# A change to a kernel

A Trainium2 kernel in raw Bass. Each change is traced through the code before it is run; then its result is given, and at the end why.

## The inputs

From the reference program:

~~~python
D_MODEL = 1024
BATCH = 1
SEQ = 256
DEPTH = 1
MIX_WIDTH = D_MODEL
MOBA_HEAD_DIM = 64
MOBA_WIDTH = MIX_WIDTH // 2
MOBA_HEADS = MOBA_WIDTH // MOBA_HEAD_DIM
MOBA_BLOCK = 256
MOBA_TOPK = 3
MOBA_Q_CHUNK = 64
GDN_HEAD_DIM = 128
GDN_WIDTH = MIX_WIDTH - MOBA_WIDTH
GDN_HEADS = GDN_WIDTH // GDN_HEAD_DIM
GDN_CONV = 4
GDN_CHUNK = 64
N_GROUPS = 4
EXPERTS_PER_GROUP = 8
EXPERT_TOPK = 2
EXPERT_FF = D_MODEL // 4
RMS_EPS = 1e-6
IN_SPLITS = (MOBA_WIDTH, MOBA_WIDTH, MOBA_WIDTH, 3 * GDN_WIDTH, GDN_WIDTH, GDN_HEADS, GDN_HEADS)
IN_PROJ_WIDTH = 3 * MOBA_WIDTH + 4 * GDN_WIDTH + 2 * GDN_HEADS
GRID_W = 64
CTX_LEN = 256
HEAD_DIM = 64
A_HEADS = 8
A_KV_HEADS = 2
A_WINDOW = 128
A_BLOCK = 128
B_HEADS = 8
NA_MAX_KH = 8
NA_KW = 16
NA_ROW_BLOCK = 2
A_WIDTH = A_HEADS * HEAD_DIM
A_KV_WIDTH = A_KV_HEADS * HEAD_DIM
B_WIDTH = B_HEADS * HEAD_DIM
MIX_WIDTH_2 = A_WIDTH + B_WIDTH
IN_COLS = A_WIDTH + 2 * A_KV_WIDTH + 3 * B_WIDTH
N_MOD = 6
ROPE_BASE = 10000.0
EPS = 1e-6
def setup_inputs(seed=0):
    out = dict(first_inputs(seed))
    for name, value in second_inputs(seed + 1).items():
        if name != "x":
            out[name + "_2"] = value
    return out
def setup_inputs(seed=0):
    import zlib
    import numpy as np
    out = dict(_drawn_inputs(seed))
    spreads = {}
    factors = {'gdn_norm': 3.549,
     'final_norm': 2.919,
     'b_mod_2': 3.455,
     'norm1_g_2': 6.725,
     'qn_a_2': 8.0,
     'kn_a_2': 8.0,
     'sink_a_2': 8.0,
     'qn_b_2': 8.0,
     'kn_b_2': 8.0,
     'rpb_b_2': 25.646,
     'on_a_2': 13.955,
     'on_b_2': 19.901,
     'norm2_g_2': 3.933}
    for name, (base, spread) in spreads.items():
        noise = np.random.default_rng([zlib.crc32(name.encode()), seed]).standard_normal(out[name].shape)
        drawn = base * np.exp(spread * noise) if base else spread * noise
        out[name] = __import__('jax').numpy.asarray(drawn.astype(out[name].dtype))
    for name, factor in factors.items():
        out[name] = (out[name] * factor).astype(out[name].dtype)
    return out
~~~

## The kernel

This version passes the check below. Parts that the changes do not touch are left out, as marked.

~~~python
from contextlib import ExitStack
import concourse.bass as bass
import numpy as np
from concourse import mybir
F32 = mybir.dt.float32
F32R = mybir.dt.float32r
I32 = mybir.dt.int32
ALU = mybir.AluOpType
ACT = mybir.ActivationFunctionType
AX = mybir.AxisListType.X
P = 128
T = 256
NB = T // P
D = 1024
KD = D // P
# ... lines 16 to 41 left out
def constants():
    cols, at = [], {}
    def put(name, a):
        full = np.zeros((P, a.shape[1]), np.float32)
        full[:a.shape[0]] = a
        at[name] = (sum(c.shape[1] for c in cols), a.shape[1])
# ... lines 48 to 85 left out
    return np.ascontiguousarray(np.concatenate(cols, 1).astype(np.float32)), at
# ... lines 87 to 93 left out
def two_blocks(nc, consts, where, i, out):
    with ExitStack() as ctx:
        def sb(name, shape, dt=F32):
            return ctx.enter_context(nc.sbuf_tensor(name, shape, dt))
        def sem(name):
            return ctx.enter_context(nc.semaphore(name))
# ... lines 100 to 106 left out
        with ExitStack() as place:
            for name, first, shape in (("hidden_parts", 2048, [P, 2, 2, 512]), ("unit_parts0", 8192, [P, 2, SLOT]),
                                       ("unit_parts1", 13824, [P, 2, SLOT]), ("column_parts", 17920, [P, 2, KD, T]),
                                       ("unit_parts2", 22016, [P, 2, SLOT])):
                if first > end:
                    place.enter_context(nc.sbuf_tensor(f"before_{name}", [P, first - end], F32))
                parts[name] = place.enter_context(nc.sbuf_tensor(name, shape, F32R))
                end = first + int(np.prod(shape[1:]))
        hid_parts, col_parts = parts["hidden_parts"], parts["column_parts"]
# ... lines 116 to 142 left out
        X, Y = ar(14372, NB, GH, P), ar(15396, NB, GH, P)
# ... lines 144 to 177 left out
        t0, t1 = ar(12800, 512), ar(13312, 512)
        fhid, fsg = ar(6144, 2, 512), ar(7168, 2, 512)
        tabs = ar(13824, 4, NB, HD)
        grows = ar(17444, NB, 512)
        PSV = [ctx.enter_context(nc.psum_tensor(f"psv{n}", [P, 512], F32)) for n in range(3)]
        PSA = [ctx.enter_context(nc.psum_tensor(f"psa{n}", [P, 512], F32)) for n in range(3)]
        PSX = [ctx.enter_context(nc.psum_tensor(f"psx{n}", [P, 512], F32)) for n in range(2)]
        rpb_pad = nc.dram_tensor("rpb_pad", (BH, 1024), F32, kind="Internal").ap()
        s_ident, s_const, s_gain, s_gate, s_rows, s_small, s_wr = map(sem, ("s_ident", "s_const", "s_gain", "s_gate", "s_rows", "s_small", "s_wr"))
        s_x = [sem(f"s_x{b}") for b in range(NB)]
        s_ctx, s_fin_bc, s_ffn_bc, s_out = map(sem, ("s_ctx", "s_fin_bc", "s_ffn_bc", "s_out"))
        s_pad0, s_pad1, s_pad2, s_bias_rows, bias_done = map(sem, ("s_pad0", "s_pad1", "s_pad2", "s_bias_rows", "bias_done"))
        v_ready, v_free, a_ready, a_free = map(sem, ("v_ready", "v_free", "a_ready", "a_free"))
        mod_ready, mod_copied = sem("mod_ready"), sem("mod_copied")
        power_req, power_done, dve_chain, act_chain = map(sem, ("power_req", "power_done", "dve_chain", "act_chain"))
        moe_unit_used, moe_onehots_picked = sem("moe_unit_used"), sem("moe_onehots_picked")
        unit_landed = [sem(f"unit_landed{n}") for n in range(NS)]
        expert_landed = [sem(f"expert_landed{n}") for n in range(MU)]
        unit2_landed = [sem(f"unit2_landed{n}") for n in range(NS)]
        squares_done, rows_normed, pad_done, silu_done, conv_done, qk_squares_done, qk_normed = map(
            sem, ("squares_done", "rows_normed", "pad_done", "silu_done", "conv_done", "qk_squares_done", "qk_normed"))
        log_decay_done, decay_rows_done, decay_exp_done, decay_arg_done, decay_done, csil_ready, csil_done, softplus_req, softplus_done = map(
            sem, ("log_decay_done", "decay_rows_done", "decay_exp_done", "decay_arg_done", "decay_done", "csil_ready", "csil_done", "softplus_req",
                  "softplus_done"))
        inverse_started, level_masked, moba_values_done, moba_values_copied = map(sem, ("inverse_started", "level_masked", "moba_values_done", "moba_values_copied"))
        moba_max_done, moba_exp_done, moba_probs_done, delta_out_done, first_block_done, attention_added = map(
            sem, ("moba_max_done", "moba_exp_done", "moba_probs_done", "delta_out_done", "first_block_done", "attention_added"))
        route_exp_req, route_exp_done, chosen_done, trips_ready = map(
            sem, ("route_exp_req", "route_exp_done", "chosen_done", "trips_ready"))
        moe_onehots_done, moe_tokens_ready, moe_tokens_copied, moe_scatter_ready, moe_scatter_copied, moe_gate_up_done, moe_silu_done, moe_hidden_done, moe_hidden_turned, moe_hidden_copied, moe_down_done, moe_down_copied, moe_sums_ready, moe_sums_added = map(
            sem, ("moe_onehots_done", "moe_tokens_ready", "moe_tokens_copied", "moe_scatter_ready", "moe_scatter_copied", "moe_gate_up_done", "moe_silu_done", "moe_hidden_done", "moe_hidden_turned", "moe_hidden_copied", "moe_down_done",
                  "moe_down_copied", "moe_sums_ready", "moe_sums_added"))
        scores2_done, exps2_done, turned2_done, probs2_copied, heads_squared = map(sem, ("scores2_done", "exps2_done", "turned2_done", "probs2_copied", "heads_squared"))
# ... lines 211 to 216 stand in the diff
        rstd = col[:, 4:6]
        gab = col[:, 8:24].rearrange("p (b n) -> p b n", b=NB)
        beta = col[:, 24:32].rearrange("p (b n) -> p b n", b=NB)
        gl = col[:, 32:40].rearrange("p (b n) -> p b n", b=NB)
        Gc = col[:, 40:48].rearrange("p (b n) -> p b n", b=NB)
        gam = col[:, 48:56].rearrange("p (b n) -> p b n", b=NB)
        bgam = col[:, 56:60]
        nbeta = col[:, 60:68].rearrange("p (b n) -> p b n", b=NB)
        kd_arg, kd = col[:, 68:72], col[:, 72:76]
        gt = col[:, 76:100].rearrange("p (n b k) -> p n b k", n=3, b=NB)
        alog = col[:, 100:104]
        mmax = col[:, 104:108]
        msum = col[:, 108:112]
        minv = col[:, 112:116]
        ssg = col[:, 116:124]
        rsg = col[:, 132:140]
        nm2 = col[:, 144:176]
        rs2 = col[:, 176:208]
        den = col[:, 208:240]
        ssn = col[:, 240:304]
        rsn = col[:, 368:432]
        mxt = col[:, 432:434]
        ss5, rs5 = col[:, 440:444], col[:, 448:452]
        trips_i = sb("trips", [P, 2], I32)
        def slot_of(n):
            return ring[:, n % NS, :]
        pre = []
        def unit512(lst, w, c0, ncols=512):
            kk = SLOT // ncols
            for k0 in range(0, KD, kk):
                lst.append((ncols, w[k0 * P:(k0 + kk) * P, c0:c0 + ncols].rearrange("(k p) n -> p k n", p=P)))
        w_in = i["w_in"].rearrange("l d n -> (l d) n")
        w_mod = i["w_mod_2"].rearrange("l d n -> (l d) n")
# ... lines 250 to 266 left out
        def mod_bank(n):
            return PSX[n % 2]
# ... lines 269 to 273 left out
        def load_expert_unit(sp, n, e0):
# ... lines 275 to 279 left out
            else:
                half, fc = divmod(n - KD, 2)
                src = w_down[bass.ds(e0, EPG), fc * P:(fc + 1) * P, half * 512:half * 512 + 512]
                sp.dma_start(v, src.rearrange("e p d -> p e d")).then_inc(expert_landed[n], 32)
        post = []
        w_out2 = i["w_out_2"].rearrange("l d n -> (l d) n")
        wg2 = i["w_gate_2"].rearrange("l d n -> (l d) n")
        wu2 = i["w_up_2"].rearrange("l d n -> (l d) n")
        wd2 = i["w_down_2"].rearrange("l d n -> (l d) n")
        unit512(post, w_in2, 1792)
        unit512(post, w_in2, 512, 256)
        for c0 in (0, 1280, 768, 1792):
            unit512(post, w_in2, c0)
        for n in range(2):
            unit512(post, w_out2, n * 512)
        FP = FFN // 256
        for n in range(FP):
            unit512(post, wg2, n * 256, 256)
            unit512(post, wu2, n * 256, 256)
            post.append((D, wd2[n * 256:(n + 1) * 256, :].rearrange("(k p) n -> p k n", p=P)))
        def slot_view(n, ncols, src):
            k = src.shape[1]
            return ring[:, n % NS, 0:k * ncols].rearrange("p (k n) -> p k n", k=k)
        def value_trips(eng):
            return eng.value_load(trips_i[0:1, 1:2], min_val=PASSES, max_val=PASSES * ROUNDS)
        tiles2 = [(b, kind, h) for b in range(NB) for kind in range(2)
                  for h in ((0, 4, 1, 5, 2, 6, 3, 7) if kind == 0 else range(8))]
        SB, TB = (PSA[0], PSA[1], PSA[2], PSV[2]), (PSV[0], PSV[1])
        NT = len(tiles2)
        def stat(n):
            b, kind, h = tiles2[n]
            return kind * 16 + b * 8 + h
        mlp = [(0, 0), (1, 0)]
        for n in range(FP):
# ... lines 314 to 320 stand in the diff
        at = {}
        freed, freed2 = [], []
        @block.tensor
        def _(pe):
            def split_product(o, l, r, first, last):
                pe.matmul(o, l[0], r[0], start=first, stop=False)
                pe.matmul(o, l[1], r[0], start=False, stop=False)
                return pe.matmul(o, l[0], r[1], start=False, stop=last)
            nv = na = nu = 0
            def v_bank():
                nonlocal nv
                nv += 1
                if nv > 3:
                    pe.wait_ge(v_free, nv - 3)
                return PSV[(nv - 1) % 3]
            def a_bank():
                nonlocal na
                na += 1
                if na > 3:
                    pe.wait_ge(a_free, na - 3)
                return PSA[(na - 1) % 3]
            def unit(k=1):
                nonlocal nu
                got = []
                for _ in range(k):
                    pe.wait_ge(unit_landed[nu % NS], 16 * (nu // NS + 1))
                    ncols, src = pre[nu]
                    got.append(slot_view(nu, ncols, src))
                    nu += 1
                return got
            ident = c("ident")
            def turn(src):
                for kp in range(KD // 2):
                    bank = v_bank() if kp % 2 == 0 else a_bank()
# ... lines 355 to 404 left out
            def mod_sums(n):
# ... lines 406 to 414 left out
                at["mod", n] = nv
# ... lines 416 to 464 left out
            for b in range(NB):
# ... lines 466 to 470 left out
                at["BT"] = nv
# ... lines 472 to 476 left out
            def level_w(n):
# ... lines 478 to 488 left out
                at["W", n] = nv
# ... lines 490 to 513 left out
            def moba_turn(h):
# ... lines 515 to 519 left out
                at["E", h] = nv
                return nv
            def moba_values(h, p_at):
# ... lines 523 to 526 left out
                elif h % 2 == 0:
                    pe.wait_ge(moba_values_copied, h // 2)
                bank = PSX[0]
# ... lines 530 to 576 left out
            at["Y"] = nv
# ... lines 578 to 601 left out
            at["x1"] = nv
            def ctx_cols(n, units, ncols, blocks=range(NB)):
                for b in blocks:
# ... lines 605 to 610 left out
                    at["ctx", n, b] = na
# ... lines 612 to 646 left out
            mXT, mCT, mG, mHT, mY, mSc = PSA[0:2], PSV[0], PSV[1], PSV[2], (PSA[2], PSX[0]), (PSX[1], PSV[0])
            for ahead in (moe_gate_up_done, moe_scatter_ready, moe_sums_ready):
                pe.sem_inc(ahead, 1)
            with pe.Fori(0, trips) as t:
# ... lines 651 to 674 left out
                for fc in range(2):
                    mm = pe.transpose(mHT[:, fc * P:(fc + 1) * P], hid[:, fc * P:(fc + 1) * P], ident)
# ... lines 677 to 679 left out
                for half in range(2):
                    for fc in range(2):
                        n = KD + 2 * half + fc
                        pe.wait_ge(expert_landed[n], 32 * t + 32)
                        w = mview(n).rearrange("p (e n) -> p e n", e=EPG)
                        for e in range(EPG):
                            mm = pe.matmul(mY[half][32 * e:32 * e + 32, :], hidT[:, fc * P + 32 * e:fc * P + 32 * e + 32],
                                           w[:, e, :], start=(fc == 0), stop=(fc == 1))
                        mm.then_inc(moe_unit_used if fc == 0 else moe_down_done, 1)
# ... lines 689 to 717 left out
            for n, (k, ncols) in enumerate(((1, 256), (2, 512), (2, 512), (2, 512), (2, 512))):
                cols2(hTx, [unit2(nu2 + m) for m in range(k)], ncols)
                for b in range(NB):
                    at["proj2", n, b] = na - NB + 1 + b
# ... lines 722 to 780 left out
            def values2(n):
# ... lines 782 to 785 left out
                bank = PSX[n // 8 % 2]
# ... lines 787 to 807 left out
                    bank = take()
                    for kk in range(4):
                        mm = pe.transpose(bank[:, kk * P:(kk + 1) * P], src[:, b, (k0 + kk) * P:(k0 + kk + 1) * P], ident)
                    mm.then_inc(ready, 1)
            out_units = [unit2(nu2 + m) for m in range(4)]
            nu2 += 4
            def project_out(b, half):
                bank = v_bank()
                for k in range(KD):
                    mm = pe.matmul(bank[:], oT[:, k, b * P:(b + 1) * P], out_units[2 * half + k // 4][:, k % 4, :],
                                   start=(k == 0), stop=(k == KD - 1))
                mm.then_inc(v_ready, 1)
            pe.wait_ge(rows_normed, 5)
            turn_block(onat, 0)
            pe.wait_ge(v_free, nv)
            pe.wait_ge(a_free, na)
            project_out(0, 0)
            pe.wait_ge(rows_normed, 6)
            turn_block(onat, 1)
            o1_at = nv
            project_out(0, 1)
            pe.wait_ge(v_free, o1_at)
            pe.wait_ge(a_free, na)
            project_out(1, 0)
            freed2.extend([(v_ready, nv)] * 2)
            pe.wait_ge(rows_normed, 7)
            turn_block(hnx, 0)
            h0_at = nv
            at["h", 0] = na
            project_out(1, 1)
            freed2.extend([(v_ready, nv)] * 2)
            pe.wait_ge(v_free, h0_at)
            pe.wait_ge(a_free, na)
            pe.wait_ge(values2_copied, 4)
# ... lines 842 to 850 stand in the diff
                return [unit_parts[q % 3][:, m, :].rearrange("p (k n) -> p k n", k=2 if kind == 2 else KD)
# ... lines 852 to 878 stand in the diff
                    if b == 0:
                        pe.wait_ge(v_free, nv)
                        pe.wait_ge(a_free, na)
            def down(n):
                wd = mlp_unit(2, n)
                pe.wait_ge(mlp_hidden_done, n + 1)
                for b in range(NB):
                    for half in range(2):
                        for fc in range(2):
                            t_, c_ = fc * T + b * P, half * 512
                            mm = split_product(acc[2 * b + half][:], [hid_parts[:, n % 2, m, t_:t_ + P] for m in range(2)],
                                               [w_[:, fc, c_:c_ + 512] for w_ in wd],
                                               n == 0 and fc == 0, n == FP - 1 and fc == 1)
                        if n == FP - 1:
                            mm.then_inc(mlp_sum_done, 1)
                if n < FP - 1:
                    mm.then_inc(mlp_down_done, 1)
            for n in range(FP):
                freed2.extend([(lower_done, mlp.index((kind, n)) + 1) for kind in range(3)])
            up_first()
            for n in range(FP):
                if n + 1 < FP:
                    up(n + 1)
                down(n)
        @block.sync
        def _(sp):
            for b in range(NB):
                sp.dma_start(xres[:, b, :], i["x"][0, b * P:(b + 1) * P, :]).then_inc(s_x[b], 16)
            v = lambda name: i[name]
            def stream(first, end):
                for n in range(first, end):
                    ncols, src = pre[n]
                    if n >= NS:
                        sp.wait_ge(*freed[n - NS])
# ... lines 913 to 940 left out
            for n in (*range(NS - 2), *range(NS, MU), NS - 2, NS - 1):
                if n < NS:
                    sp.wait_ge(*freed[NPRE - NS + n])
                elif n == NS:
                    sp.wait_ge(v_free, at["x1"])
# ... lines 946 to 948 left out
            def expert_slot_free(n, t):
                if n == KD - 1:
                    sp.wait_ge(moe_gate_up_done, t + 1)
                elif n in (KD + 1, KD + 3):
# ... lines 953 to 978 left out
        def _(act):
            na = 0
            nch = 0
            def link(ins):
                nonlocal nch
                nch += 1
                ins.then_inc(act_chain, 1)
                act.wait_ge(act_chain, nch)
# ... lines 987 to 993 left out
            def squares(src, dst):
                for b in range(NB):
                    act.activation(dst[:, b, :], src[:, b, :], ACT.Square, accum_out=ss[:, b:b + 1]).then_inc(squares_done, 1)
            def turned(dst, scale=None, shift=None):
                for kp in (1, 3):
                    bank = a_take()
                    for kk in range(2):
                        k = 2 * kp + kk
                        b_ = bank[:, kk * T:(kk + 1) * T]
                        if scale is None:
                            ins = act.activation(dst[:, k, :], b_, ACT.Copy)
                        elif shift is None:
                            ins = act.activation(dst[:, k, :], b_, ACT.Copy, scale=scale[:, k:k + 1])
                        else:
                            ins = act.activation(dst[:, k, :], b_, ACT.Identity, scale=scale[:, k:k + 1],
# ... lines 1009 to 1018 left out
            act.activation(csil[:, :, 0], vc[:, ROWS["c"]:ROWS["c"] + KD], ACT.Silu)
            act.activation(csil[:, :, 1], vc[:, ROWS["c_ctx"]:ROWS["c_ctx"] + KD], ACT.Silu).then_inc(csil_done, 1)
# ... lines 1021 to 1025 left out
            for b in range(NB):
                bank = a_take()
                act.activation(z[:, b, :], bank[:], ACT.Silu).then_inc(a_free, 1)
# ... lines 1029 to 1037 left out
            for n in range(3):
                act.wait_ge(conv_done, n + 1)
                act.activation(g[:, 4 * n:4 * n + 4, :], g[:, 4 * n:4 * n + 4, :], ACT.Silu).then_inc(silu_done, 1)
# ... lines 1041 to 1043 left out
            def x_mod(n):
                act.wait_ge(mod_ready, n + 1)
                if n >= 2:
                    act.wait_ge(v_ready, at["mod", n - 2])
# ... lines 1048 to 1062 left out
            def level_xy(n):
                for b in range(NB):
                    for dst in ([X] if n < LEVELS - 1 else []) + [Y]:
                        bank = a_take()
                        act.activation(dst[:, b, :, :], bank[:].rearrange("p (h j) -> p h j", h=GH),
                                       ACT.Copy).then_inc(a_free, 1)
            def moba_exp(h):
                act.wait_ge(moba_max_done, h + 1)
                if h >= 2:
                    act.wait_ge(v_ready, at["E", h - 2])
# ... lines 1073 to 1078 left out
            def x_moba(pair):
                act.wait_ge(moba_values_done, 2 * pair + 2)
                act.activation(mixT[:, pair, :], PSX[0][:, 0:T], ACT.Copy).then_inc(moba_values_copied, 1)
# ... lines 1082 to 1089 left out
            act.wait_ge(v_ready, at["E", MH - 1])
# ... lines 1091 to 1094 left out
            act.wait_ge(v_ready, at["Y"])
            for b in range(NB):
                act.activation(sqc[:, b, :], hnc[:, b, :], ACT.Square, accum_out=ss5[:, b:b + 1]).then_inc(squares_done, 1)
            act.wait_ge(v_free, at["x1"])
# ... lines 1099 to 1105 left out
            def a_out(dsts):
                for dst in dsts:
                    bank = a_take()
                    act.activation(dst, bank[:, 0:dst.shape[1]], ACT.Copy).then_inc(a_free, 1)
# ... lines 1110 to 1120 left out
            mXT, mCT, mG, mY = PSA[0:2], PSV[0], PSV[1], (PSA[2], PSX[0])
            for ahead in (moe_tokens_copied, moe_down_copied):
                act.sem_inc(ahead, 1)
            with act.Fori(0, trips) as t:
# ... lines 1125 to 1134 left out
                act.activation(sg[:], mG[:, 0:FF], ACT.Silu).then_inc(moe_silu_done, 1)
# ... lines 1136 to 1156 left out
            def turned_block(dst, b, scale, shift=None):
                bank = a_take()
                for kk in range(4):
                    k = 4 + kk
                    d_, b_ = dst[:, k, b * P:(b + 1) * P], bank[:, kk * P:(kk + 1) * P]
# ... lines 1162 to 1175 left out
                                   ACT.Square, accum_out=ss5[:, 2 * b + kind:2 * b + kind + 1]).then_inc(heads_squared, 1)
            for n in range(NT + 2):
                if n < NT:
                    act.wait_ge(max2_done, n + 1)
                    if n >= 4:
                        act.wait_ge(turned2_done, n - 3)
                    act.activation(E2[:, n % 4, :], SB[n % 4][:], ACT.Exp, bias=nm2[:, stat(n):stat(n) + 1],
                                   accum_out=rs2[:, stat(n):stat(n) + 1]).then_inc(exps2_done, 1)
                if n >= 2:
                    m = n - 2
                    act.wait_ge(turned2_done, m + 1)
                    if m >= 4:
                        act.wait_ge(values2_done, m - 3)
                    act.activation(PT2[:, m % 4, :], TB[m % 2][:], ACT.Copy).then_inc(probs2_copied, 1)
                if n == SINK_AT:
                    sink_exp(0)
                if n == SQUARES_AT:
                    head_squares(0)
            def upper(q):
                kind, n = mlp[q]
                u_ = at["mlp"] + 3 * n + kind
                act.wait_ge(unit2_landed[u_ % NS], 16 * (u_ // NS + 1))
                if q >= 3:
                    act.wait_ge(*mlp_used(q - 3))
                act.activation(unit_parts[q % 3][:, 0, :], slot_of(NPRE + u_), ACT.Copy).then_inc(upper_done, 1)
            sink_exp(1)
            turned_block(oT, 0, vc[:, ROWS["on_a"]:ROWS["on_a"] + KD])
            head_squares(1)
            turned_block(oT, 1, vc[:, ROWS["on_a"]:ROWS["on_a"] + KD])
            act.wait_ge(values2_done, NT)
            act.wait_ge(heads_squared, 2 * NB)
            upper(0)
            for b in range(NB):
                act.wait_ge(attention_added, b + 1)
# ... lines 1210 to 1222 stand in the diff
            nv = nch = nrs = nsq = 0
            vec = nc.vector
            def link(ins):
                nonlocal nch
                nch += 1
                ins.then_inc(dve_chain, 1)
                dve.wait_ge(dve_chain, nch)
            def v_take():
                nonlocal nv
                nv += 1
                dve.wait_ge(v_ready, nv)
                return PSV[(nv - 1) % 3]
            def rsqrt(src, dst, n, scale=None):
                nonlocal nrs
                vec.tensor_scalar(dst, src, 1.0 / n, EPS, ALU.mult, ALU.add).then_inc(power_req, 1)
                nrs += 1
                dve.wait_ge(power_done, nrs)
                if scale is not None:
                    link(vec.tensor_scalar(dst, dst, scale, None, ALU.mult))
            def turned(dst, scale=None, shift=None):
                for kp in (0, 2):
                    bank = v_take()
                    for kk in range(2):
                        k = 2 * kp + kk
                        b_ = bank[:, kk * T:(kk + 1) * T]
                        if scale is None:
                            ins = vec.tensor_copy(dst[:, k, :], b_)
                        elif shift is None:
                            ins = vec.tensor_scalar(dst[:, k, :], b_, scale[:, k:k + 1], None, ALU.mult)
                        else:
                            ins = vec.tensor_scalar(dst[:, k, :], b_, scale[:, k:k + 1], shift[:, k:k + 1],
                                                    ALU.mult, ALU.add)
                    ins.then_inc(v_free, 1)
            def normed(src, dst, gain=None, own=False):
# ... lines 1257 to 1260 left out
                for b in range(NB):
                    if gain is None:
                        ins = vec.tensor_scalar(dst[:, b, :], src[:, b, :], rstd[:, b:b + 1], None, ALU.mult)
                    else:
                        ins = vec.scalar_tensor_tensor(dst[:, b, :], src[:, b, :], rstd[:, b:b + 1], gain,
# ... lines 1266 to 1280 left out
            def conv(n):
                dve.wait_ge(a_free, 2 + 2 * (n + 1))
                for cc in range(4 * n, 4 * n + 4):
                    w = [vc[:, ROWS["conv"] + r * GQKV + cc:ROWS["conv"] + r * GQKV + cc + 1] for r in range(TAPS)]
                    link(vec.tensor_scalar(g[:, cc, :], convin[:, cc, 0:T], w[0], None, ALU.mult))
                    for r in range(1, TAPS):
                        ins = vec.scalar_tensor_tensor(g[:, cc, :], convin[:, cc, r:r + T], w[r], g[:, cc, :],
                                                       ALU.mult, ALU.add)
# ... lines 1289 to 1303 left out
            link(vec.tensor_tensor(gt[:, 0], gab[:, :, 0:4], dtb, ALU.add))
# ... lines 1305 to 1308 left out
            link(vec.tensor_tensor(gt[:, 0], gt[:, 1], gt[:, 2], ALU.add))
# ... lines 1310 to 1326 left out
            def mod_cols(n):
                bank = v_take()
                vec.tensor_tensor(modT[:, 4 * n:4 * n + 4, :], bank[:, 0:8].rearrange("p (k r) -> p k r", k=4),
                                  bcol[:, 4 * n:4 * n + 4].unsqueeze(2).broadcast_to((P, 4, 2)),
                                  ALU.add).then_inc(v_free, 1)
                if n in (4, 5, 10, 11):
# ... lines 1333 to 1336 left out
                    vec.tensor_tensor(gv, gv, bank[:], ALU.add).then_inc(v_free, 1)
# ... lines 1338 to 1372 left out
            def level_w():
                for b in range(NB):
                    bank = v_take()
                    for h in range(GH):
                        ins = vec.scalar_tensor_tensor(Wm[:, b, h, :], bank[:, h * P:(h + 1) * P],
                                                       nbeta[:, b, h:h + 1], c("ident"), ALU.mult, ALU.add)
                    ins.then_inc(v_free, 1)
            def moba_max(h):
# ... lines 1381 to 1383 left out
                vec.scalar_tensor_tensor(mS[:, h % 2, :], bank[:, 0:384], MD ** -0.5, c("causal"),
                                         ALU.mult, ALU.add).then_inc(v_free, 1)
                dve.wait_ge(v_free, nv)
                for b in range(NB):
                    s0, n = b * P, (b + 1) * P
                    ins = vec.tensor_reduce(mmax[:, 2 * (h % 2) + b:2 * (h % 2) + b + 1], mS[:, h % 2, s0:s0 + n],
                                            AX, ALU.max, negate=True)
# ... lines 1391 to 1417 left out
            for h in range(GH):
                ins = vec.scalar_tensor_tensor(R[:, h, :], bank[:, h * P:(h + 1) * P], bgam[:, h:h + 1], bv[:, 1, h, :],
                                               ALU.mult, ALU.add)
# ... lines 1421 to 1427 left out
            vec.tensor_tensor(o[:, 1], o[:, 1], heads(bank[:]), ALU.add).then_inc(v_free, 1)
            dve.wait_ge(v_free, nv)
            link(vec.tensor_tensor(Wm[:], o[:], o[:], ALU.mult))
            link(vec.tensor_reduce(ssg, Wm.rearrange("p b h j -> p (b h) j"), AX, ALU.add))
            vec.tensor_scalar(rsg, ssg, 1.0 / GD, EPS, ALU.mult, ALU.add).then_inc(power_req, 1)
# ... lines 1433 to 1441 left out
            for n, (r, name, c0) in enumerate(((0, "norm1", 8), (1, "norm1", 8), (0, "norm2", 32))):
                vec.scalar_tensor_tensor(modA[:, n, :], modT[:, c0:c0 + KD, r], 1.0,
                                         vc[:, ROWS[name]:ROWS[name] + KD], ALU.add, ALU.mult)
# ... lines 1445 to 1454 left out
            for half in range(2):
                for b in range(NB):
                    bank = v_take()
                    xv = xres[:, b, half * 512:half * 512 + 512]
                    vec.tensor_tensor(xv, xv, bank[:], ALU.add).then_inc(v_free, 1)
# ... lines 1460 to 1486 left out
            link(vec.tensor_reduce(gm, lg[:, :, 0:NG], AX, ALU.max))
# ... lines 1488 to 1490 left out
            link(vec.tensor_reduce(gmw, gw[:], AX, ALU.max))
# ... lines 1492 to 1494 left out
            link(vec.tensor_reduce(ing[:], picked.rearrange("p b g e -> p b e g"), AX, ALU.add))
            link(vec.tensor_reduce(im, ing[:], AX, ALU.max))
            vec.tensor_tensor(ing[:], ing[:], over(im, EG), ALU.subtract).then_inc(route_exp_req, 1)
            dve.wait_ge(route_exp_done, 1)
            link(vec.tensor_reduce(gsum, gp[:], AX, ALU.add))
            for m, src, w_, wm, oh in ((m1, ing, w1, wm1, oh1), (m2, rem, w2, wm2, oh2)):
                if src is rem:
                    link(vec.scalar_tensor_tensor(rem[:], oh1[:], -2.0, ing[:], ALU.mult, ALU.add))
                link(vec.tensor_reduce(m, src[:], AX, ALU.max))
                link(vec.tensor_tensor(w_[:], src[:], over(m, EG), ALU.is_equal))
                link(vec.tensor_tensor(w_[:], w_[:], tie_e, ALU.mult))
                link(vec.tensor_reduce(wm, w_[:], AX, ALU.max))
                link(vec.tensor_tensor(oh[:], w_[:], over(wm, EG), ALU.is_equal))
            link(vec.tensor_tensor(dn, m1, m2, ALU.add))
# ... lines 1509 to 1514 left out
            link(vec.tensor_tensor(wi[:], wi[:], w2[:], ALU.add))
            link(vec.tensor_tensor(s8[:], oh1[:], oh2[:], ALU.add))
# ... lines 1517 to 1522 left out
            link(vec.scalar_tensor_tensor(pos[:], bank[:, 0:2 * NE].rearrange("p (b e) -> p b e", b=NB), 1.0, self_,
                                          ALU.add, ALU.mult))
            vec.tensor_reduce(cmax, bank[:, 2 * NE:3 * NE], AX, ALU.max).then_inc(v_free, 1)
            dve.wait_ge(v_free, nv)
            for r in range(ROUNDS):
                vec.tensor_scalar(posall[:, :, r * NE:(r + 1) * NE], pos[:], -1.0 - SLOTS * r, None, ALU.add)
                vec.tensor_copy(comball[:, :, r * NE:(r + 1) * NE], comb.rearrange("p b g e -> p b (g e)"))
            link(vec.tensor_scalar(trips_i[:, 0:1], cmax, float(SLOTS - 1), None, ALU.add))
# ... lines 1531 to 1535 left out
            mG, mHT, mSc = PSV[1], PSV[2], (PSX[1], PSV[0])
            for ahead in (moe_hidden_done, moe_hidden_copied, moe_sums_added):
                dve.sem_inc(ahead, 1)
            with dve.Fori(0, trips) as t:
# ... lines 1540 to 1550 left out
                for half in range(2):
                    for b in range(NB):
# ... lines 1553 to 1556 left out
                        vec.tensor_tensor(xv, xv, mSc[b][:], ALU.add).then_inc(moe_sums_added, 1)
# ... lines 1558 to 1564 left out
            for n in range(2):
# ... lines 1566 to 1568 left out
                for w_ in range(2):
                    def part(v_, w__):
                        return v_.rearrange("p (u w s) -> p u w s", u=2, w=2)[:, :, w__, :]
                    for b in range(NB):
                        ins = vec.tensor_tensor(part(tabs[:, 2 * n + 1, b, :], w_), part(c("sin")[:, b * HD:(b + 1) * HD], w_),
                                                part(gain, 1 - w_), ALU.mult)
            link(ins)
            def qk_norm(views, a_tiles, gain, rope, scale=None):
                nh = views[0].shape[1] // HD
                for b in range(NB):
# ... lines 1579 to 1582 left out
                    link(vec.tensor_reduce(ssn[:, b * nh:(b + 1) * nh], tt, AX, ALU.add))
                rsqrt(ssn[:, 0:2 * nh], rsn[:, 0:2 * nh], HD, scale)
                for b in range(NB):
# ... lines 1586 to 1591 left out
                    else:
                        link(vec.tensor_tensor(tt, xv, tabs[:, 2 * gain, b, :].unsqueeze(1).broadcast_to((P, nh, HD)),
                                               ALU.mult))
                        for u_ in range(2):
                            for w_ in range(2):
                                a_, o_ = 32 * u_ + 16 * w_, 32 * u_ + 16 * (1 - w_)
# ... lines 1598 to 1600 left out
                        ins = vec.tensor_tensor(xv, tt, ta, ALU.add)
# ... lines 1602 to 1604 left out
            qk_norm([pA[:, b, 512:640] for b in range(NB)], [at["proj2", 0, b] for b in range(NB)], 1, True)
            dve.wait_ge(qk2_normed, 1)
            qk_norm([cA[:, b, 0:128] for b in range(NB)], [at["ctx", 0, b] for b in range(NB)], 1, False)
            dve.wait_ge(qk2_normed, 2)
            qk_norm([pA[:, b, 0:512] for b in range(NB)], [at["proj2", 1, b] for b in range(NB)], 0, True, 0.125)
            dve.wait_ge(qk2_normed, 3)
            qk_norm([pB[:, b, 512:1024] for b in range(NB)], [at["proj2", 2, b] for b in range(NB)], 3, False)
            dve.wait_ge(qk2_normed, 4)
            qk_norm([cB[:, b, 0:512] for b in range(NB)], [at["ctx", 1, b] for b in range(NB)], 3, False)
            dve.wait_ge(qk2_normed, 5)
            qk_norm([pB[:, b, 0:512] for b in range(NB)], [at["proj2", 3, b] for b in range(NB)], 2, False, 0.125)
            for dst, chunks in ((kaT, 1), (kcaT, 1), (qaT, 4), (kbT, 4), (kcbT, 4), (qbT, 4)):
                for cp in range(0, chunks, 2):
                    w_ = min(2, chunks - cp)
                    bank = v_take()
                    vec.tensor_copy(dst[:, cp:cp + w_, :],
                                    bank[:, 0:w_ * T].rearrange("p (k t) -> p k t", k=w_)).then_inc(v_free, 1)
            def turned_block(dst, b, scale, shift=None):
                bank = v_take()
                for k in range(4):
                    d_, b_ = dst[:, k, b * P:(b + 1) * P], bank[:, k * P:(k + 1) * P]
                    if shift is None:
                        ins = vec.tensor_scalar(d_, b_, scale[:, k:k + 1], None, ALU.mult)
                    else:
                        ins = vec.tensor_scalar(d_, b_, scale[:, k:k + 1], shift[:, k:k + 1], ALU.mult, ALU.add)
                ins.then_inc(v_free, 1)
            def outputs(k):
                dve.wait_ge(values2_done, 8 * (k + 1))
                vec.tensor_copy(onat[:, k // 2, 512 * (k % 2):512 * (k % 2) + 512], PSX[k % 2][:]).then_inc(values2_copied, 1)
            def sink_arg(b):
                vec.tensor_tensor(den[:, 8 * b:8 * b + 8], nm2[:, 8 * b:8 * b + 8], sink[:], ALU.add).then_inc(sink_req, 1)
            def both(v, b):
                return v.rearrange("p (k b h) -> p b k h", k=2, b=NB)[:, b]
            def divide(b):
                dve.wait_ge(exps2_done, 16 * (b + 1))
                dve.wait_ge(sink_exp_done, b + 1)
                link(vec.tensor_tensor(den[:, 8 * b:8 * b + 8], den[:, 8 * b:8 * b + 8], rs2[:, 8 * b:8 * b + 8], ALU.add))
# ... lines 1642 to 1656 left out
            for n in range(NT + 4):
                if n < NT:
# ... lines 1659 to 1662 left out
                    if kind == 0:
                        link(vec.tensor_reduce(mxt[:, n % 2:n % 2 + 1], src, AX, ALU.max))
                        vec.tensor_scalar(nm2[:, j:j + 1], mxt[:, n % 2:n % 2 + 1], sink[:, h:h + 1], -1.0,
                                          ALU.max, ALU.mult).then_inc(max2_done, 1)
                    else:
                        vec.tensor_reduce(nm2[:, j:j + 1], src, AX, ALU.max, negate=True).then_inc(max2_done, 1)
# ... lines 1669 to 1682 left out
            def add_attention(b, half):
# ... lines 1684 to 1690 left out
                ins = vec.tensor_tensor(xv, xv, tm, ALU.add)
                if half == 0:
                    link(ins)
                else:
                    ins.then_inc(attention_added, 1)
            def normed_block(b):
                nonlocal nsq
                nsq += 1
                dve.wait_ge(squares_done, nsq)
                rsqrt(ss[:, b:b + 1], rstd[:, b:b + 1], D)
                vec.tensor_scalar(hnx[:, b, :], xres[:, b, :], rstd[:, b:b + 1], None, ALU.mult).then_inc(rows_normed, 1)
            def lower(q):
                dve.wait_ge(upper_done, q + 1)
                kind, n = mlp[q]
                hi, lo = (unit_parts[q % 3][:, m, :] for m in range(2))
                vec.tensor_tensor(lo, slot_of(NPRE + at["mlp"] + 3 * n + kind), hi, ALU.subtract).then_inc(lower_done, 1)
            def split_columns(b):
                dve.wait_ge(v_free, nv)
                dve.wait_ge(a_free, at["h", b])
                hi, lo = (col_parts[:, m, :, b * P:(b + 1) * P] for m in range(2))
                link(vec.tensor_copy(hi, h3T[:, :, b * P:(b + 1) * P]))
                vec.tensor_tensor(lo, h3T[:, :, b * P:(b + 1) * P], hi, ALU.subtract).then_inc(columns_split, 1)
            add_attention(0, 0)
            turned_block(oT, 1, vc[:, ROWS["on_a"]:ROWS["on_a"] + KD])
            add_attention(0, 1)
            normed_block(0)
            add_attention(1, 0)
            turned_block(h3T, 0, modA[:, 2, :], modT[:, 24:32, 0])
            split_columns(0)
            lower(0)
            add_attention(1, 1)
            normed_block(1)
            lower(1)
# ... lines 1724 to 1745 stand in the diff
                dve.wait_ge(mlp_sum_done, m + 1)
                if m >= 2:
                    dve.wait_ge(result_done, m - 1)
                xv = xres[:, b, half * 512:half * 512 + 512]
                link(vec.tensor_tensor(tm, acc[m][:], gbc[:, 1, half * 512:half * 512 + 512], ALU.mult))
                vec.tensor_tensor(xv, xv, tm, ALU.add).then_inc(result_done, 1)
        @block.gpsimd
        def _(pool):
            nrs = 0
            pl = nc.gpsimd
            def power(dst):
                nonlocal nrs
                nrs += 1
                pool.wait_ge(power_req, nrs)
                pl.tensor_tensor(dst, dst, c("neghalf")[:, 0:dst.shape[1]], ALU.pow).then_inc(power_done, 1)
            pl.memset(csil[:], 0.0).then_inc(csil_ready, 1)
            pl.memset(convin[:, :, 0:TAPS - 1], 0.0).then_inc(pad_done, 1)
            pl.memset(padr[0:BH, :], 0.0).then_inc(s_pad0, 1)
            pool.wait_ge(s_pad0, 1)
            pool.dma_start(padr[0:BH, 48:48 + 15 * 64].rearrange("h (r c) -> h r c", c=64)[:, :, 0:31],
                           i["rpb_b_2"].rearrange("l h r c -> (l h) r c")).then_inc(s_pad1, 16)
            pool.wait_ge(s_pad1, 16)
            pool.dma_start(rpb_pad, padr[0:BH, :]).then_inc(s_pad2, 16)
            pool.wait_ge(s_ident, 16)
            power(rstd)
            pool.wait_ge(s_const, 16)
            pool.wait_ge(qk_normed, 2)
            start = c("ident").unsqueeze(1).broadcast_to((P, NB * GH, P))
            for dst in (X, Y):
                pl.tensor_copy(dst.rearrange("p b h j -> p (b h) j"), start).then_inc(inverse_started, 1)
            for n in range(LEVELS):
                if n == 0:
                    pool.wait_ge(v_free, at["BT"])
                    pool.wait_ge(a_ready, 14)
                if n >= 2:
                    pool.wait_ge(v_ready, at["W", n - 2])
# ... lines 1782 to 1790 left out
            for b in range(NB):
                mask = c("columns")[:, b * T:(b + 1) * T].unsqueeze(1).broadcast_to((P, BH, T))
                pl.tensor_tensor(bias[b], bias[b], mask, ALU.add).then_inc(bias_done, 1)
# ... lines 1794 to 1817 left out
~~~

## The check

Each version is built for the chip and then run in the instruction-level simulator with its race detector on. The run must end, and the outputs must be finite and agree with the reference within bounds. A version can fail by a data race, a semaphore race, a deadlock, NaN or inf, wrong values, a read of memory that it has not written, or a refusal by the build. The simulator fills memory that was never written with NaN and refuses most reads of bytes that still belong to an earlier tile.

## Change 1, to the kernel above

~~~diff
--- before.py
+++ after.py
@@ -211,6 +211,7 @@
         upper_done, lower_done, columns_split = map(sem, ("upper_done", "lower_done", "columns_split"))
         qk2_normed, max2_done, sink_req, sink_exp_done, values2_done, values2_copied, heads_divided = map(
             sem, ("qk2_normed", "max2_done", "sink_req", "sink_exp_done", "values2_done", "values2_copied", "heads_divided"))
+        mlp_gate_summed, mlp_up_summed = sem("mlp_gate_summed"), sem("mlp_up_summed")
         mlp_bank_ready, mlp_down_done, mlp_gate_done, mlp_hidden_done, mlp_sum_done, result_done, dbg = map(
             sem, ("mlp_bank_ready", "mlp_down_done", "mlp_gate_done", "mlp_hidden_done", "mlp_sum_done", "result_done", "dbg"))
         ss = col[:, 0:2]
@@ -314,7 +315,7 @@
             mlp += [(m, n + 1) for m in range(2) if n + 1 < FP] + [(2, n)]
         def mlp_used(q):
             kind, n = mlp[q]
-            return (mlp_down_done, n + 1) if kind == 2 else (mlp_bank_ready, 2 * n + 1 + kind)
+            return (mlp_down_done, n + 1) if kind == 2 else (mlp_bank_ready, 4 * n + 2 + 2 * kind)
         def mlp_behind(n):
             return [q for q in range(3 * n + 2 if n else 3, 3 * n + 5) if q < len(mlp)]
         block = ctx.enter_context(nc.Block())
@@ -842,9 +843,11 @@
             fv = [PSV[(nv + m) % 3] for m in range(3)]
             fa = [PSA[(na + m) % 3] for m in range(3)]
             at["ffn"] = fv, fa
-            acc = (PSX[0], PSX[1], fv[2], fa[2])
+            acc = (PSX[0], PSX[1], fv[0], fa[0])
             at["mlp"] = nu2
-            GU = ((fv[1], fa[1]), (fv[0], fa[0]))
+            GU = ((fv[1], fv[2]), (fa[1], fa[2]))
+            def both_parts(bank, t_0, t_1):
+                return bank[:].rearrange("p (m t) -> p m t", m=2)[:, :, t_0:t_1]
             def mlp_unit(kind, n):
                 q = mlp.index((kind, n))
                 pe.wait_ge(lower_done, q + 1)
@@ -852,27 +855,29 @@
                         for m in range(2)]
             def hidden(w, bank, fc, t_0, t_1):
                 for k in range(KD):
-                    mm = split_product(bank[:, fc * T + t_0:fc * T + t_1], [w_[:, k, fc * P:(fc + 1) * P] for w_ in w],
-                                       [col_parts[:, m, k, t_0:t_1] for m in range(2)], k == 0, k == KD - 1)
+                    hi, lo = (w_[:, k, fc * P:(fc + 1) * P] for w_ in w)
+                    pe.matmul(both_parts(bank, t_0, t_1), hi, col_parts[:, :, k, t_0:t_1], start=(k == 0), stop=False)
+                    mm = pe.matmul(bank[:, t_0:t_1], lo, col_parts[:, 0, k, t_0:t_1], start=False, stop=(k == KD - 1))
                 return mm
             def up(n):
-                if n >= 2:
-                    pe.wait_ge(mlp_hidden_done, n - 1)
                 for kind in range(2):
                     w = mlp_unit(kind, n)
                     for fc in range(2):
-                        mm = hidden(w, GU[n % 2][kind], fc, 0, T)
-                    mm.then_inc(mlp_bank_ready, 1)
+                        pe.wait_ge((mlp_gate_summed, mlp_up_summed)[kind], 2 * n - 1 + fc)
+                        hidden(w, GU[fc][kind], fc, 0, T).then_inc(mlp_bank_ready, 1)
             def up_first():
+                sums_at = nv
                 for b in range(NB):
                     pe.wait_ge(columns_split, b + 1)
                     for kind in range(2):
                         w = mlp_unit(kind, 0)
+                        if b == 0 and kind == 1:
+                            pe.wait_ge(v_free, sums_at)
                         for fc in range(2):
-                            mm = hidden(w, GU[0][kind], fc, b * P, (b + 1) * P)
-                        if b == NB - 1:
-                            mm.then_inc(mlp_bank_ready, 1)
-                        elif kind == 0:
+                            mm = hidden(w, GU[fc][kind], fc, b * P, (b + 1) * P)
+                            if b == NB - 1:
+                                mm.then_inc(mlp_bank_ready, 1)
+                        if b == 0 and kind == 0:
                             pe.wait_ge(rows_normed, 8)
                             turn_block(hnx, 1)
                             at["h", 1] = na
@@ -1210,13 +1215,15 @@
                 act.activation(hnx[:, b, :], xres[:, b, :], ACT.Square, accum_out=ss[:, b:b + 1]).then_inc(squares_done, 1)
                 turned_block(h3T, b, modA[:, 2, :], modT[:, 24:32, 0])
                 upper(b + 1)
-            G = (at["ffn"][0][1], at["ffn"][0][0])
             for n in range(FP):
-                act.wait_ge(mlp_bank_ready, 2 * n + 1)
-                if n >= 2:
-                    act.wait_ge(mlp_hidden_done, n - 1)
-                act.activation(fsg[:, n % 2, :], G[n % 2][:], ACT.Silu).then_inc(mlp_gate_done, 1)
-                for q in mlp_behind(n):
+                behind = mlp_behind(n)
+                for q in behind[:1]:
+                    upper(q)
+                for fc in range(2):
+                    act.wait_ge(mlp_gate_summed, 2 * n + 1 + fc)
+                    gate = fsg[:, n % 2, fc * T:(fc + 1) * T]
+                    act.activation(gate, gate, ACT.Silu).then_inc(mlp_gate_done, 1)
+                for q in behind[1:]:
                     upper(q)
         @block.vector
         def _(dve):
@@ -1724,22 +1731,30 @@
             turned_block(h3T, 1, modA[:, 2, :], modT[:, 24:32, 0])
             split_columns(1)
             lower(2)
-            U = (at["ffn"][1][1], at["ffn"][1][0])
+            GU = ((at["ffn"][0][1], at["ffn"][0][2]), (at["ffn"][1][1], at["ffn"][1][2]))
+            def summed(dst, bank):
+                return vec.tensor_reduce(dst, bank[:].rearrange("p (m t) -> p t m", m=2), AX, ALU.add)
             for n in range(FP):
                 behind = mlp_behind(n)
                 for q in behind[:1]:
                     lower(q)
-                dve.wait_ge(mlp_bank_ready, 2 * n + 2)
-                dve.wait_ge(mlp_gate_done, n + 1)
+                for fc in range(2):
+                    dve.wait_ge(mlp_bank_ready, 4 * n + 1 + fc)
+                    summed(fsg[:, n % 2, fc * T:(fc + 1) * T], GU[fc][0]).then_inc(mlp_gate_summed, 1)
+                for fc in range(2):
+                    dve.wait_ge(mlp_bank_ready, 4 * n + 3 + fc)
+                    summed(fhid[:, n % 2, fc * T:(fc + 1) * T], GU[fc][1]).then_inc(mlp_up_summed, 1)
+                dve.wait_ge(mlp_up_summed, 2 * n + 2)
+                dve.wait_ge(mlp_gate_done, 2 * n + 2)
                 if n >= 2:
                     dve.wait_ge(mlp_down_done, n - 1)
-                link(vec.tensor_tensor(fhid[:, n % 2, :], fsg[:, n % 2, :], U[n % 2][:], ALU.mult))
+                link(vec.tensor_tensor(fhid[:, n % 2, :], fsg[:, n % 2, :], fhid[:, n % 2, :], ALU.mult))
                 hi, lo = hid_parts[:, n % 2, 0, :], hid_parts[:, n % 2, 1, :]
                 link(vec.tensor_copy(hi, fhid[:, n % 2, :]))
                 vec.tensor_tensor(lo, fhid[:, n % 2, :], hi, ALU.subtract).then_inc(mlp_hidden_done, 1)
                 for q in behind[1:]:
                     lower(q)
-            acc = (PSX[0], PSX[1], at["ffn"][0][2], at["ffn"][1][2])
+            acc = (PSX[0], PSX[1], at["ffn"][0][0], at["ffn"][1][0])
             for m in range(2 * NB):
                 b, half = divmod(m, 2)
                 tm = (t0, t1)[m % 2]
~~~

### Trace

1. The hunks in order.
   - Semaphores `mlp_gate_summed` and `mlp_up_summed` are added.
   - `mlp_used` counts `mlp_bank_ready` as `4n+2+2*kind`.
   - PE: `acc` moves to `fv[0], fa[0]`. `GU` is indexed `[fc][kind]` over `fv[1], fv[2], fa[1], fa[2]`. `hidden` becomes a two-part matmul plus a low-part matmul.
   - `up` and `up_first` get new waits and increments.
   - ACT: Silu runs in place on `fsg`, and one `upper` moves ahead of it.
   - DVE: PSUM parts are summed by `tensor_reduce` into `fsg` and `fhid`, and the product runs in place in `fhid`.

2. Arithmetic of `hidden`. The first matmul moves `col_parts[:, :, k, t_0:t_1]`, which is 2x256 = 512 columns in `up` and 2x128 in `up_first`, into `both_parts` of the same shape. That is one 2 KiB bank. The second adds lo x column-hi into `bank[:, t_0:t_1]`. Part 0 is hi·chi + lo·chi and part 1 is hi·clo; their sum is the three products of the old `split_product`.

3. Written bits. In `up` at k=0, start clears the bank and all 512 columns are overwritten and set, so the lo matmul accumulates. In `up_first` with b=0, columns 0..127 and 256..383 complete all eight k. With b=1, start clears every bit of the bank but no data, then writes 128..255 and 384..511. Does a later matmul touch the b=0 columns with cleared bits? No: the lo matmul for b=1 writes 128..255 only. The b=0 sums remain. The matmul with `stop=True` writes only part 0; the Trainium skill's PSUM page says `last_mm` has no observable effect on hardware and that hardware allows a synchronised partial read.

4. Which banks are still in use when `GU` is first written? Counting v banks from `turn_block(onat, 0)`: #1, then project #2, turn #3, project #4, project #5, turn(hnx,0) #6, project(1,1) #7. With each `turn_block` taking one v and one a bank, as DVE's `turned_block` takes one, `fv[0]` is the bank of #5 and of the next take #8, `fv[1]` that of #6, and `fv[2]` that of #7. The wait on `h0_at` frees through #6, which covers `fv[1]`. `fv[2]` still holds project_out(1,1). The new `pe.wait_ge(v_free, sums_at)` with `sums_at = nv` (#7) comes before kind 1 writes it. `fa[1]` and `fa[2]` are covered by `pe.wait_ge(a_free, na)`.

5. Can that wait stall? DVE reaches `add_attention(1, 1)` after `split_columns(0)` and `lower(0)`, none of which needs PE's kind 1. It frees #7, then `normed_block(1)` gives rows_normed 8 and lets `turn_block(hnx, 1)` go. The wait is met.

6. `turn_block(hnx, 1)` takes #8, i.e. `fv[0]`, and `fa[0]`, now `acc` banks. After the b=0 kinds PE waits `v_free, nv` and `a_free, na`, so both are emptied before `down(0)`. PSX is covered by `values2_copied, 4`. DVE's final `acc` names the same four banks in the same order.

7. Counts of `mlp_bank_ready`. `up_first` increments only at b=1: gate fc0, fc1 give 1, 2 and up gives 3, 4. `up(1)` gives 5 to 8. DVE waits `4n+1+fc` and `4n+3+fc`: n=0 is 1, 2, 3, 4 and n=1 is 5 to 8. `mlp_used` gives 2 and 4 for n=0, 6 and 8 for n=1, each the last matmul that reads that unit.

8. Bank reuse in `up`. At n=1 the wait is `2n-1+fc` = 1, 2; DVE's sum for n=0, fc is increment `fc+1`. At n=2 it is 3, 4, the sums of n=1. Every rewrite follows the read of its own bank, for gate and up separately. The old `hidden_done` wait is no longer needed for these banks.

9. Deadlock question, `upper` moved up. The `mlp` order is (0,0),(1,0),(0,1),(1,1),(2,0),(0,2),(1,2),(2,1). n=0: ACT `upper(3)` needs bank_ready 2, which `up_first` gives alone. DVE `lower(3)`, then the sums, then Silu; `upper(4)` needs 4. PE `up(1)` needs lower_done 3 and 4 and the sums of n=0, all available. `down(0)` needs lower_done 5, which DVE gives after the product; the product needs gate_done 2, which ACT gives before `upper(4)`.
   n=1: `upper(5)` needs bank_ready 6, from gate units in `up(1)` that need only gate_summed 2. `upper(6)` needs 8, `upper(7)` needs down_done 1. At n=2 `upper(8)` needs bank_ready 10, from `up(2)` after `down(0)`. Last trip: behind is only `3FP-1`, whose predecessor `3FP-4` is (0, FP-1), count `4(FP-1)+2`, and `up(FP-1)` is issued before. No cycle appears.

10. `fsg` hazards. ACT waits `mlp_gate_summed, 2n+1+fc` before reading and rewriting exactly that half. DVE waits `mlp_gate_done, 2n+2` before the product. DVE's rewrite at n+2 follows that product, which is linked, and follows ACT's access through the same gate_done wait. The removed `hidden_done` wait on ACT is thus replaced.

11. `fhid` hazards. The reduce at n now writes `fhid[:, n%2]` before the `mlp_down_done` wait. The last reader is the lo subtraction of n-2, signalled by `mlp_hidden_done`. Is it ordered? PE issues `up(n)` after `down(n-2)`, which waited `mlp_hidden_done, n-1`; DVE waits bank_ready `4n+3` before writing. That closes it. `hid_parts` is still written after `mlp_down_done, n-1`. The product reads the new `fhid` after `mlp_up_summed, 2n+2`, covering its own engine's pipeline.

12. First trip, older contents at arena 6144..8191. DVE's first `fsg` write follows bank_ready 1, hence columns_split 2, hence ACT's a_free for `h3T` block 1. ACT then only does `upper` into `unit_parts`. No earlier compute access stays unordered; the arena neighbours themselves are left out.

13. Legality. `tensor_reduce` has one PSUM input, fp32, stride 256 over m of 2, output [P,256] fp32 in SBUF. The product's inputs are both SBUF starting at partition 0. Matmul output is at most 512 columns in one bank. ACT and DVE do not read a bank PE is writing: each of the four is guarded singly. By the printed lists, two more semaphores stay within the 256 on the core, of which some are reserved.

14. Forecast: no fault was found. The riskiest new access is kind 1's first write into `fv[2]`, which holds the last projection; `pe.wait_ge(v_free, sums_at)` closes it. Remaining doubt lies with the part-1 columns that never see `stop=True` and with unseen lines. A pass is expected.

Verdict before the run: it passes the check (chance of passing: 87 in 100).

### Result

The version passed the check. It also gave the right result on a Trainium2 chip.

## Why change 1 passed

A near version failed with a data race:

~~~text
PsumBankConflict: PSUM bank conflict (core 0): PE WRITE(psa0) and the earlier Activation READ(psa0) both use PSUM bank 3, partitions 0-31, and nothing orders them: the earlier instruction is Activation instruction #278 and engine PE is only synchronized with Activation instructions through #274.
Prior Instruction I-4081 : ACT Activation out=[dt.float32@arena_set+1920:[[28836, 128], [1, 128]]] in=[dt.float32@psa0_set+384:[[512, 128], [1, 128]], dt.float32@mod_cols_set+62:[[96, 128], [2, 1]], dt.float32@mod_gains_set+23:[[24, 128], [1, 1]], 0] func=ActivationFunctionType.Identity  update:S[a_free]++1
[cut]
~~~

From that version to this one:

~~~diff
--- before.py
+++ after.py
@@ -844,7 +844,7 @@
             fa = [PSA[(na + m) % 3] for m in range(3)]
             at["ffn"] = fv, fa
-            acc = (PSX[0], PSX[1], fv[2], fa[2])
+            acc = (PSX[0], PSX[1], fv[0], fa[0])
             at["mlp"] = nu2
-            GU = ((fv[1], fa[1]), (fv[0], fa[0]))
+            GU = ((fv[1], fv[2]), (fa[1], fa[2]))
             def both_parts(bank, t_0, t_1):
                 return bank[:].rearrange("p (m t) -> p m t", m=2)[:, :, t_0:t_1]
@@ -867,8 +867,11 @@
                         hidden(w, GU[fc][kind], fc, 0, T).then_inc(mlp_bank_ready, 1)
             def up_first():
+                sums_at = nv
                 for b in range(NB):
                     pe.wait_ge(columns_split, b + 1)
                     for kind in range(2):
                         w = mlp_unit(kind, 0)
+                        if b == 0 and kind == 1:
+                            pe.wait_ge(v_free, sums_at)
                         for fc in range(2):
                             mm = hidden(w, GU[fc][kind], fc, b * P, (b + 1) * P)
@@ -1729,5 +1732,5 @@
             split_columns(1)
             lower(2)
-            GU = ((at["ffn"][0][1], at["ffn"][1][1]), (at["ffn"][0][0], at["ffn"][1][0]))
+            GU = ((at["ffn"][0][1], at["ffn"][0][2]), (at["ffn"][1][1], at["ffn"][1][2]))
             def summed(dst, bank):
                 return vec.tensor_reduce(dst, bank[:].rearrange("p (m t) -> p t m", m=2), AX, ALU.add)
@@ -1752,5 +1755,5 @@
                 for q in behind[1:]:
                     lower(q)
-            acc = (PSX[0], PSX[1], at["ffn"][0][2], at["ffn"][1][2])
+            acc = (PSX[0], PSX[1], at["ffn"][0][0], at["ffn"][1][0])
             for m in range(2 * NB):
                 b, half = divmod(m, 2)
~~~

The easiest place to break is `up_first`. Between kinds 0 and 1 at b=0, PE runs `turn_block(hnx, 1)`, which takes the next banks, `fv[0]` and `fa[0]`. The waits on `v_free, nv` and `a_free, na` come only after both kinds. This version keeps all gate and up sums in `GU = ((fv[1], fv[2]), (fa[1], fa[2]))` and gives the turn's banks to `acc`, first written in `down(0)`, after those waits.

The near version had `GU = ((fv[1], fa[1]), (fv[0], fa[0]))`, indexed `[fc][kind]`. Kind 1, fc 1 therefore wrote `fa[0]` at b=0 while ACT could still be reading the transpose. The message names an Identity read of `psa0` at +384, writing +1920 = 7·256+128, the k=7 slice of `h3T` block 1. The PE write is not named; it is likely that matmul. The turn would likely also have overwritten the gate fc 1 sums of block 0 in `fv[0]`.

Before the change those lines were safe because `GU[0]` alone, `fv[1]` and `fa[1]`, was used in `up_first`.

The deciding rule, from the message and the PSUM page alike: two engines on one bank and quadrant need an order, whatever the address. `pe.wait_ge(v_free, sums_at)` guards `fv[2]`, the last projection's bank; no run isolates it.

The trace in hindsight. The forecast was right. Steps 4 and 6 decided it: no `GU` bank is `fv[0]` or `fa[0]`, and the turned banks are drained before `down(0)`. Step 14 ranked `fv[2]` riskiest, while the near run broke on `fa[0]`, which step 6 had closed.

Step 9 is false where it says the gate units in `up(1)` "need only gate_summed 2": `mlp_unit(0, 1)` is q=2, so they also wait `lower_done` 3. The order stays free of a cycle.

Step 4's one v and one a bank per turn, and step 12's arena neighbours, rest partly on left-out lines. The simulator and chip runs settle the doubt about part-1 columns without `stop=True`.

To carry over. When PSUM accumulators are reassigned among rotating banks, list every take that falls between their first and last partial write, here the transpose between two kinds, and check that none shares a bank with them before its reader's wait.
